# A change to a kernel

A Trainium2 kernel in Tile. Each change is traced through the code before it is run; then its result is given, and at the end why.

## The inputs

From the reference program:

~~~python
D_MODEL = 1024
BATCH = 1
SEQ = 1024
DEPTH = 1
CHUNK = 64
N_LEFT_CHUNKS = 8
HEAD_DIM = 64
N_HEADS_A = 8
N_HEADS_B = 8
WIDTH_A = N_HEADS_A * HEAD_DIM
WIDTH_B = N_HEADS_B * HEAD_DIM
MIX_WIDTH = WIDTH_A + WIDTH_B
MAX_REL = 128
Q_BLOCK = 128
D_FF = 2816
CONV_WIDTH = 3
EPS = 1e-6
NEG_INF = -1e30
kernel_name = "hybrid_chunked_stickbreaking_convffn"
_drawn_inputs = setup_inputs
def setup_inputs(seed: int = 0) -> dict:
    key = jax.random.key(seed)
    ks = jax.random.split(key, 16)
    f32 = jnp.float32
    x = jax.random.normal(ks[0], (BATCH, SEQ, D_MODEL), f32)
    norm1_g = 1.0 + 0.02 * jax.random.normal(ks[1], (DEPTH, D_MODEL), f32)
    w_in = jax.random.normal(ks[2], (DEPTH, D_MODEL, 3 * MIX_WIDTH), f32) * D_MODEL ** -0.5
    rel_bias = 0.1 * jax.random.normal(ks[3], (DEPTH, N_HEADS_A, 2 * MAX_REL + 1), f32)
    norm_a_g = 1.0 + 0.02 * jax.random.normal(ks[4], (DEPTH, WIDTH_A), f32)
    norm_b_g = 1.0 + 0.02 * jax.random.normal(ks[5], (DEPTH, WIDTH_B), f32)
    w_out = jax.random.normal(ks[6], (DEPTH, MIX_WIDTH, D_MODEL), f32) * MIX_WIDTH ** -0.5
    norm2_g = 1.0 + 0.02 * jax.random.normal(ks[7], (DEPTH, D_MODEL), f32)
    w_ffn_in = jax.random.normal(ks[8], (DEPTH, D_MODEL, 2 * D_FF), f32) * D_MODEL ** -0.5
    conv_w = jax.random.normal(ks[9], (DEPTH, CONV_WIDTH, 2 * D_FF), f32) * CONV_WIDTH ** -0.5
    conv_b = 0.01 * jax.random.normal(ks[10], (DEPTH, 2 * D_FF), f32)
    w_ffn_out = jax.random.normal(ks[11], (DEPTH, D_FF, D_MODEL), f32) * D_FF ** -0.5
    final_g = 1.0 + 0.02 * jax.random.normal(ks[12], (D_MODEL,), f32)
    return {"x": x, "norm1_g": norm1_g, "w_in": w_in, "rel_bias": rel_bias,
            "norm_a_g": norm_a_g, "norm_b_g": norm_b_g, "w_out": w_out,
            "norm2_g": norm2_g, "w_ffn_in": w_ffn_in, "conv_w": conv_w,
            "conv_b": conv_b, "w_ffn_out": w_ffn_out, "final_g": final_g}
def setup_inputs(seed=0):
    import zlib
    import numpy as np
    out = dict(_drawn_inputs(seed))
    spreads = {}
    factors = {'norm_a_g': 5.319, 'norm_b_g': 5.129, 'norm2_g': 5.023, 'conv_b': 8.0, 'final_g': 2.887}
    for name, (base, spread) in spreads.items():
        noise = np.random.default_rng([zlib.crc32(name.encode()), seed]).standard_normal(out[name].shape)
        drawn = base * np.exp(spread * noise) if base else spread * noise
        out[name] = __import__('jax').numpy.asarray(drawn.astype(out[name].dtype))
    for name, factor in factors.items():
        out[name] = (out[name] * factor).astype(out[name].dtype)
    return out
~~~

## The kernel

This version passes the check below. Parts that the changes do not touch are left out, as marked.

~~~python
from contextlib import ExitStack, contextmanager
import concourse.bass as bass
import concourse.tile as tile
from concourse import mybir
from concourse._compat import with_exitstack
from concourse.masks import make_identity
F32 = mybir.dt.float32
F32R = mybir.dt.float32r
BF16 = mybir.dt.bfloat16
AF = mybir.ActivationFunctionType
ALU = mybir.AluOpType
AX = mybir.AxisListType
P = 128
T = 1024
D = 1024
KT = 8
G = 2
GW = 512
FF = 2816
NF = FF // P
EPS = 1e-6
NEG = -1e30
EMAX = float(2.0 ** 60)
K_ORDER = (tuple(range(8)), (0, 4, 1, 5, 2, 6, 3, 7))
RING = 7
POOL_I = (0, 3, 6)
T_SLOTS = {
    "t2": ("s0", "s1", "s2", "s3"), "t3": ("s11", "s6", "x0", "x1"), "t4": ("x2", "x4", "x5", "h0"),
}
CHUNKS = (range(5), range(5, 10))
LAST = ((0, 3), (3, 6), (6, 8))
POOLD = (2, 6)
POOLM = (2,)
RATE_B, LEAD_B = 32.0, 8.0
RATES_A, LEAD_A = (27.0, 27.0, 27.5, 28.5), 4.0
DRAIN = 1.6
PAUSE = 0.66
LATE = 3
SQ_LAG = 2
WARM = 10
TAIL_A = (6, 8, 4)
# ... lines 42 to 44 left out
C_N = 216
def r32(ap):
    return ap.bitcast(F32)
# ... lines 48 to 60 left out
):
    nc = tc.nc
    V, S, PE, GP = nc.vector, nc.scalar, nc.tensor, nc.gpsimd
    cp = ctx.enter_context(tc.tile_pool(name="cp", bufs=1))
    wp = ctx.enter_context(tc.tile_pool(name="wp", bufs=2))
    ps = ctx.enter_context(tc.tile_pool(name="ps", bufs=2, space=bass.MemoryType.PSUM))
    dp = ctx.enter_context(tc.tile_pool(name="dp", bufs=1, space=bass.MemoryType.DRAM))
    pools = {}
    @contextmanager
    def stage(name):
        with tc.tile_pool(
            name=f"{name}p", bufs=2, space=bass.MemoryType.PSUM, reuse_waits="tile"
        ) as pools["psum"]:
            with tc.tile_pool(name=f"{name}s", bufs=2, reuse_waits="tile") as pools["sbuf"]:
                yield
    def big(name):
        return pools["psum"].tile([P, 2 * GW], F32, tag="big", name=name)
    def zbank(name):
        return pools["psum"].tile([P, GW], F32, tag="z", name=name, bufs=4)
    def med(name):
        return ps.tile([P, GW], F32, tag="med", name=name)
    def pj(name):
        return ps.tile([P, GW], F32, tag="pj", name=name)
    def one(tag, name, dt=F32, shape=(P, T), pool=cp):
        return pool.tile(list(shape), dt, tag=tag, name=name)
    cst = one("cst", "cst", shape=(P, C_N))
    nc.scalar.dma_start(cst, consts)
    def c1(off):
        return cst[:, off : off + 1]
# ... lines 90 to 96 left out
    tmpc = tmp_pool.enter_context(tc.tile_pool(name="tp", bufs=1)).tile([P, 2 * P], F32, tag="tmpc", name="tmpc")
# ... lines 98 to 122 left out
    def sub(out, a, b, eng=None):
        (eng or V).tensor_tensor(out=out, in0=a, in1=r32(b), op=ALU.subtract)
    def split(hi, lo, src, eng=None):
        S.copy(hi, src)
        sub(lo, src, hi, eng)
    def weights(src, name, pool=wp, tags=("wh", "wl"), eng=None, raw=None, lo_eng=None, bufs=None):
        if raw is None:
            raw = wp.tile([P, D], F32, tag="wr", name=f"{name}_r", bufs=1)
        if src is not None:
            (eng or nc.sync).dma_start(raw, src)
        hi = pool.tile([P, D], F32R, tag=tags[0], name=f"{name}_h", bufs=bufs)
        lo = pool.tile([P, D], F32R, tag=tags[1], name=f"{name}_l", bufs=bufs)
        split(hi, lo, raw, lo_eng)
        return hi, lo
    def rows(g):
        return slice(g * GW, (g + 1) * GW)
    def mm3(outs, wh, wl, sl, mh, ml, first, last, groups=(0, 1)):
        for i, (w, t) in enumerate(((wh, mh), (wh, ml), (wl, mh))):
            for o, g in zip(outs, groups):
                PE.matmul(
                    o, w[:, sl], t[:, rows(g)],
                    start=first and i == 0, stop=last and i == 2,
                )
    def cols(k):
        return slice(k * P, (k + 1) * P)
    def root(r, sums, width):
        S.activation(r, sums, AF.Sqrt, bias=eps, scale=1.0 / width)
        V.reciprocal(r, r)
    def totals(sums, nc_, name):
        o = med(f"{name}_ms")
        for n, s in enumerate(sums):
            for c in range(nc_):
                PE.matmul(
                    o[:, 2 * c : 2 * c + 2], s[:, cols(c)], ones[:, :2],
                    start=n == 0 and c == 0, stop=n == len(sums) - 1, skip_group_check=True,
                )
        return o[:, : 2 * nc_].rearrange("p (c u) -> p c u", u=2)[:, :, 0]
    def rstd(sums, c0, c1, width, rn, name):
        root(rn[:, c0:c1], totals(sums, c1 - c0, name), width)
    def across(ob, rn, c0, c1):
        for c in range(c0, c1):
            PE.transpose(ob[:, cols(c - c0)], rn[:, c : c + 1].to_broadcast([P, P]), ident)
    def spread(rn, c0, c1, rb, name):
        ob = med(f"{name}_rb")[:, : (c1 - c0) * P]
        across(ob, rn, c0, c1)
        S.copy(rb, ob)
    def hpair(k, name, tags=None):
        th, tl = tags or (f"h{k}", f"l{k}")
        return one(th, f"{name}h{k}", F32R), one(tl, f"{name}l{k}", F32R)
# ... lines 172 to 174 left out
    with tc.tile_pool(name="kp", bufs=2) as kp:
        rb1 = kp.tile([P, T], F32, tag="rb", name="rb1", bufs=1)
        def work(tag, name, dt=F32):
            return pools["sbuf"].tile([P, 2 * GW], dt, tag=tag, name=name)
        def half_work(tag, name, dt=F32, bufs=4):
            return pools["sbuf"].tile([P, GW], dt, tag=tag, name=name, bufs=bufs)
        def slot(k, name, dt=F32):
            return one(f"x{k}", name, dt, pool=cp if k < 8 else kp) if k < 8 else kp.tile(
                [P, T], dt, tag=f"x{k}", name=name, bufs=1
            )
# ... lines 185 to 188 left out
        zero = kp.tile([P, 2 * GW], BF16, tag="tmp", name="zero")
        V.memset(zero, 0.0)
        warm = pj("warm")
        for _ in range(WARM):
            PE.matmul(warm, zero[:, :P], zero[:, :GW], start=True, stop=True)
        def preload(src, name, tag, pool=wp, tags=("wh", "wl"), bufs=None):
            return weights(src, name, pool, tags, raw=work(tag, f"{name}_r"), bufs=bufs)
        halves = (slice(0, GW), slice(GW, T))
        raw = work("wa", "q0_r")
        pre = {12: (wp.tile([P, D], F32R, tag="wh", name="q0_h"), wp.tile([P, D], F32R, tag="wl", name="q0_l"))}
# ... lines 199 to 204 left out
        def enter(k, r):
            a, b, t = hh[k][:, r], hl[k][:, r], xin[k][:, r]
            S.activation(a, t, AF.Copy, scale=c1(C_G1 + k))
            V.scalar_tensor_tensor(
                out=b, in0=t, scalar=c1(C_G1 + k), in1=r32(a), op0=ALU.mult, op1=ALU.subtract
            )
        def square(k):
            t = xin[k]
            if k % 2:
                GP.tensor_tensor(out=t, in0=t, in1=t, op=ALU.mult)
            else:
                S.activation(t, t, AF.Square)
            if k < 2:
                sums.append(t)
            else:
                V.tensor_tensor(out=sums[k % 2], in0=sums[k % 2], in1=t, op=ALU.add)
# ... lines 221 to 240 left out
        V.tensor_tensor(out=sums[0], in0=sums[0], in1=sums[1], op=ALU.add)
        pre[0] = preload(w_v[0], "v0_0", "wa", kp, ("y1", "y2"), 1)
        pre[1] = preload(w_v[1], "v0_1", "wb", kp, ("x10", "x11"), 1)
        def project(ct, outs, name):
            wh, wl = weights(w_in[ct], name, lo_eng=GP)
            for g in range(G):
                for k in range(KT):
                    mm3(outs[g : g + 1], wh, wl, cols(k), hh[k], hl[k], k == 0, k == KT - 1, (g,))
                    yield 0.65
        def scaled(o, g, scale, name):
            f = kp.tile([P, GW], F32, tag="tmp", name=f"{name}_f{g}")
            V.scalar_tensor_tensor(
                out=f, in0=o, scalar=scale, in1=rb1[:, rows(g)], op0=ALU.mult, op1=ALU.mult
            )
            return f
        A, B = slice(0, 64), slice(64, 128)
        qk_of, v_of = {}, {}
        def stack_q(n, outs):
            s = 6 * (n % 2)
            qa, qb = slot(s, f"qa{n}", F32R), slot(s + 1, f"qb{n}", F32R)
            for g in range(G):
                f, r = scaled(outs[g], g, 0.125, f"q{n}"), rows(g)
                S.copy(qa[A, r], f[A, :])
                S.copy(qb[B, r], f[B, :])
                sub(qa[B, r], f[A, :], qa[A, r])
                sub(qb[A, r], f[B, :], qb[B, r])
                yield
            qk_of[n] = [qa, qb]
# ... lines 269 to 310 left out
        def project_v(n):
            u0 = 2 * (n // 2)
            us = [pre[i] if n == 0 else weights(w_v[u0 + i], f"v{n}_{i}", lo_eng=GP) for i in range(2)]
            for i in range(2):
                v_of[n + i] = kp.tile([P, T], F32, tag="v", name=f"v{n + i}", bufs=4)
# ... lines 316 to 337 left out
        HS = (A, B)
        class BlockB:
            def __init__(self, n, g, j):
                self.n, self.g, self.j, self.nm = n, g, j, f"b{n}_{g}_{j}"
                self.d = j - 4 * g
                self.c0 = 0 if self.d < 0 else min(self.d, 2) * P
                self.w = GW - self.c0
                self.cost = self.w / 4864
# ... lines 346 to 376 left out
            def suffix(self):
# ... lines 378 to 382 left out
                pair = pool.tile([P, 2 * GW], F32, tag=tag, name=f"a{nm}", bufs=1)
# ... lines 384 to 396 left out
                if j > 0:
                    self.e = kp.tile([P, GW], F32, tag="eb", name=f"e{nm}")
# ... lines 399 to 416 left out
        def load_bias(p):
            bias = kp.tile([P, 2, 2 * P], F32, tag="eb", name=f"bias{p}")
            nc.sync.dma_start(bias, toep[:, 2 * p : 2 * p + 2, :])
            for h in range(2):
                V.tensor_scalar(
                    out=bias[:, h, :], in0=bias[:, h, :], scalar1=c1(C_TB + 2 * p + h),
                    scalar2=None, op0=ALU.subtract,
                )
                GP.memset(bias[0:64, h, 192:256], NEG)
            return bias
        class BlockA:
            def __init__(self, p, i):
                self.p, self.i, self.n = p, i, p + 4
                self.nk = min(i + 1, 5)
                self.j0 = i + 1 - self.nk
                self.cost = self.nk / 30
                self.pr = [None, None]
            def scores(self, h):
# ... lines 435 to 455 left out
                st = kp.tile([P, 4], F32, tag="st", name=f"st{nm}", bufs=4)
# ... lines 457 to 460 left out
                pr = pools["sbuf"].tile([P, 5 * P], F32, tag="ws", name=f"p{nm}", bufs=3)
# ... lines 462 to 471 left out
            def turn(self, h):
                nk, nm = self.nk, f"a{self.p}_{self.i}"
                m = min(nk, 4)
                if h == 0:
                    self.pt = pools["sbuf"].tile([P, 10, P], F32, tag="pt", name=f"pt{nm}")
# ... lines 477 to 485 left out
            def output(self):
                p, i, nk, j0 = self.p, self.i, self.nk, self.j0
                v = v_of[self.n]
                if i % 4 == 0:
                    yq_of[p] = kp.tile([P, GW], F32, tag="sq", name=f"yq{p}_{i}", bufs=1)
# ... lines 491 to 501 left out
                if i == 3:
                    yh[p] = kp.tile([P, T], F32R, tag=f"y{p}", name=f"yh{p}", bufs=1)
                    if p < 2:
                        yl[p] = work("wq", f"yl{p}", F32R)
                    else:
                        yl[p] = kp.tile([P, T], F32R, tag="v", name=f"yl{p}", bufs=4)
# ... lines 508 to 514 left out
        x2, yh, yl, yb_of, yq_of, bias_of = {}, {}, {}, {}, {}, {}
        rbb_of, sq_of = {}, {}
        def gained(i, y, rb, g):
            r = rows(g)
            V.scalar_tensor_tensor(
                out=y, in0=y, scalar=c1(C_GY + i), in1=rb[:, r], op0=ALU.mult, op1=ALU.mult
            )
            split(yh[i][:, r], yl[i][:, r], y, GP)
        def spread_b():
            rbb = kp.tile([P, T], F32, tag="v", name="rbb", bufs=4)
            for g in range(G):
                spread(rn2, 4 * g, 4 * g + 4, rbb[:, rows(g)], f"nb_{g}")
            return rbb
        def prepare_b(rbb, g):
            for i in range(4, 8):
                if g == 0:
                    yh[i], yl[i] = hpair(i, "y")
                y = kp.tile([P, GW], F32, tag="tmp", name=f"yb{i}_{g}")
                nc.sync.dma_start(y, spill[i - 4][:, rows(g)])
                gained(i, y, rbb, g)
                yield PAUSE
        def out_part(wh, wl, base, d, g, name):
            o = pj(f"{name}_{d}_{g}")
            for k in range(base, base + 4):
                off = (k - base) * 256 + (d % 2) * P
                mm3([o], wh, wl, slice(off, off + P), yh[k], yl[k], k == base, k == base + 3, (g,))
                if k < base + 3:
                    yield 0.65
            if base == 0:
                f = kp.tile([P, GW], F32, tag="tmp", name=f"{name}f_{d}_{g}")
                V.tensor_tensor(out=f, in0=o, in1=rba[:, rows(g)], op=ALU.mult)
                o = f
            V.tensor_tensor(out=x2[d][:, rows(g)], in0=x2[d][:, rows(g)], in1=o, op=ALU.add)
            yield 0.65
        def out_b(dps, before_g1=()):
            for dp in dps:
                wh, wl = weights(w_out[dp], f"wob{dp}")
                ds = (2 * dp, 2 * dp + 1)
                for d in ds:
                    x2[d] = one(X2_TAGS[d], f"x2_{d}")
                    nc.sync.dma_start(x2[d], xT[d])
                for g in range(G):
                    if g == 1 and dp == dps[0]:
                        yield from before_g1
                    for d in ds:
                        yield from out_part(wh, wl, 4, d, g, "pb")
# ... lines 561 to 582 left out
        at = {"qk": -1, "av": -1}
# ... lines 584 to 601 left out
        def run(amount):
            done[0] -= amount
            while done[0] < 0:
                c = next(fill, None)
                if c is None:
                    done[0] = 0.0
                    return
                done[0] += c
        def need(n):
            def missing():
                return len(qk_of.get(n, ())) < 6 or n not in v_of
            while missing():
                c = next(fill)
                if c is not None:
                    done[0] += c
                elif missing():
                    raise RuntimeError("the filler waits for attention that waits for it")
        spill = [dp.tile([P, T], F32, tag=f"s{n}", name=f"spill{n}") for n in range(4)]
        x2_d = [dp.tile([P, T], F32, tag=f"x2{d}", name=f"x2d{d}") for d in range(KT)]
        with stage("b"):
# ... lines 622 to 625 left out
            for b in range(len(blocks) + 2):
                cur = blocks[b] if b < len(blocks) else None
                step = (cur.cost * RATE_B if cur else DRAIN) / 3
                if cur:
                    if cur.g == 0 and cur.j == 0:
                        need(cur.n)
                        yb_of[cur.n] = kp.tile([P, T], F32, tag=f"y{(0, 1, 2, 1)[cur.n]}", name=f"y{cur.n}", bufs=1)
# ... lines 633 to 640 left out
                if 0 <= b - 2 < len(blocks):
                    o = blocks[b - 2]
                    o.output()
                    if o.g == 1 and o.j == 7:
                        n, y = o.n, yb_of[o.n]
                        at["av"] = n
                        nc.sync.dma_start(spill[n], y)
                        for g in range(G):
                            S.activation(y[:, rows(g)], y[:, rows(g)], AF.Square)
                        if n:
                            GP.tensor_tensor(out=yb_of[0], in0=yb_of[0], in1=y, op=ALU.add)
                run(step)
        a_stage = stage("a")
        a_stage.__enter__()
        blocks = [BlockA(p, i) for p in range(4) for i in range(KT)]
        run(LEAD_A)
        def add_last(g):
            a = rn3[:, 4 * g : 4 * g + 4]
            V.tensor_tensor(out=a, in0=a, in1=totals([yq_of[3]], 4, f"na{g}"), op=ALU.add)
        bias_of[0] = load_bias(0)
        for b in range(len(blocks) + 2):
# ... lines 662 to 665 left out
            if b == len(blocks):
                at["qk"] = 7
            if cur and cur.i == 0:
                n, p = cur.n, cur.p
                at["qk"] = n - 1
                need(n)
            if b in (2, 3):
                g = b - 2
                V.tensor_copy(
                    rn2[:, 4 * g : 4 * g + 4], totals([yb_of[0][:, rows(g)]], 4, f"nb_{g}")
                )
                if g == 1:
# ... lines 678 to 683 left out
            if cur and cur.p == 3 and cur.i in (3, 4):
                g = cur.i - 3
                V.tensor_copy(
                    rn3[:, 4 * g : 4 * g + 4], totals([sq_of[0][:, rows(g)]], 4, f"na_{g}")
                )
            if ending and ending.p == 3 and ending.i == 4:
                add_last(0)
            for h in range(2):
# ... lines 692 to 694 left out
                if ending and h == 0:
                    ending.output()
                    if ending.i == 7:
                        at["av"] = ending.n
                    if ending.i % 4 == 3:
                        p, r = ending.p, rows(ending.i // 4)
                        yq = yq_of[p]
                        if p == 0:
                            if ending.i == 3:
                                sq_of[0] = kp.tile([P, T], F32, tag="y3", name="sq_a", bufs=1)
# ... lines 705 to 714 left out
        for _ in range(TAIL_A[0]):
            next(fill, None)
        add_last(1)
        root(rn3, rn3, 512)
        rba = kp.tile([P, T], F32, tag="rb", name="rba", bufs=1)
        for _ in range(TAIL_A[1]):
            next(fill, None)
        for g in range(G):
            for _ in range(TAIL_A[2]):
                next(fill, None)
            spread(rn3, 4 * g, 4 * g + 4, rba[:, rows(g)], f"na_{g}")
        for _ in fill:
            pass
        def norm_part(d, r, accs, pool, name):
            x2_part(x2, d, r, accs, pool, name)
        def x2_part(x2, d, r, accs, pool, name, sq=None):
            own = KT - len(accs)
            if d == 0 or d > own:
                S.activation(accs[max(d - own, 0)], x2[d][:, r], AF.Square)
            else:
                if sq is None:
                    sq = pool.tile([P, GW], F32, tag="sq", name=f"{name}_sq{d}", bufs=1)
                sq = sq[:, : r.stop - r.start]
                S.activation(sq, x2[d][:, r], AF.Square)
                GP.tensor_tensor(out=accs[0], in0=accs[0], in1=sq, op=ALU.add)
        wa = [
            weights(w_out[4 + dp], f"woa{dp}", pool, (hi, lo), bufs=bufs)
            for dp, (pool, hi, lo, bufs) in enumerate((
                (wp, "wh", "wl", None), (wp, "wh", "wl", None),
                (kp, "x8", "x9", 1), (kp, "x10", "x11", 1),
            ))
        ]
        acc0 = kp.tile([P, 2 * GW], F32, tag="v", name="n2_acc0", bufs=4)
        accs = {0: [acc0[:, rows(i)] for i in range(2)]}
        hp2 = [None] * KT
        def second_norm(g):
            r = rows(g)
            rstd(accs[g], 4 * g, 4 * g + 4, D, rn1, f"n2_{g}")
            yield
            ob = med(f"n2_{g}_rb")
            across(ob, rn1, 4 * g, 4 * g + 4)
            for k in K_ORDER[g]:
                if g == 0:
                    hp2[k] = hpair(k, "h2", H2_TAGS.get(k))
                f = x2[k][:, r]
                V.scalar_tensor_tensor(
                    out=f, in0=f, scalar=c1(C_G2 + k), in1=ob, op0=ALU.mult, op1=ALU.mult
                )
                split(hp2[k][0][:, r], hp2[k][1][:, r], f)
                yield
        own_order = tc.manual_schedule(engines={V.engine, S.engine, GP.engine})
        norms = [second_norm(g) for g in range(G)]
        up_w = {}
        def first_weights(ct):
            up_w[ct] = weights(None, f"up{ct}", raw=up_r[ct])
        for g in range(G):
            if g == 1:
                at1 = wp.tile([P, 2 * GW], F32, tag="wr", name="n2_at1", bufs=1)
                accs[1] = [at1[:, rows(i)] for i in range(2)]
                up_r = {ct: kp.tile([P, D], F32, tag="v", name=f"up{ct}_r", bufs=4) for ct in (0, NF)}
                for ct in (0, NF):
                    nc.sync.dma_start(up_r[ct], w_up[ct])
                own_order.__enter__()
            for d in range(KT):
                for _ in out_part(*wa[d // 2], 0, d, g, "pa"):
                    pass
                nc.sync.dma_start(x2_d[d][:, rows(g)], x2[d][:, rows(g)])
                norm_part(d, rows(g), accs[g], kp, f"n2_{g}")
                for _ in range((0, (1, 1, 1, 1, 1, 1, 1, 2)[d])[g]):
                    next(norms[0])
                if g == 1 and d == 4:
                    first_weights(0)
        first_weights(NF)
        a_stage.__exit__(None, None, None)
    with stage("ffn"):
        fp = pools["sbuf"]
        lo, hi = halves
        def at(slot, name, dt=F32):
            pool = wp if slot == "wr" else fp if slot[0] == "s" else cp
            return pool.tile([P, T], dt, tag=slot, name=name, bufs=1)
        def minus(out, a, b, eng):
            eng.tensor_tensor(out=out, in0=a, in1=b, op=ALU.subtract)
        def plus(out, a, b, eng):
            eng.tensor_tensor(out=out, in0=a, in1=b, op=ALU.add)
        def piece(src, name, eng=None):
            h, l = [fp.tile([P, GW], F32R, tag=t, name=f"{name}{t}", bufs=RING) for t in ("ph", "pl")]
            split(h, l, src, eng)
            return h, l
        def conv(ct, o, t):
            S.activation(t, o, AF.Identity, bias=c1(C_CB + ct), scale=c1(C_W2 + ct))
            for lag, c in ((1, C_W1), (2, C_W0)):
                V.scalar_tensor_tensor(
                    out=t[:, lag:], in0=o[:, : T - lag], scalar=c1(c + ct),
                    in1=t[:, lag:], op0=ALU.mult, op1=ALU.add,
                )
        act_d = [dp.tile([P, T], F32, tag=f"a{f}", name=f"act{f}") for f in range(NF)]
        tt, up_p, up_raw = {}, {}, {}
        scratch = [at(f"s{12 + i}", f"scr{i}") for i in range(2)]
        RAWS = (("s4", "s5"), ("wr", "x3"))
        def load_up(f):
            up_raw[f] = [at(t, f"up{ct}_r") for t, ct in zip(RAWS[f % 2], (f, NF + f))]
            for t, ct in zip(up_raw[f], (f, NF + f)):
                nc.sync.dma_start(t, w_up[ct])
        def prepare_up(f):
            g, v = up_raw.pop(f)
            wh, wl = [wp.tile([P, D], F32R, tag=t, name=f"up{f}{t}") for t in ("wh", "wl")]
            split(wh, wl, g, V)
            p = up_p[f] = {"a11": (wh[:, lo], wl[:, lo]), "a12": (wh[:, hi], wl[:, hi])}
            if f == 3:
                yield
            e = V if f < 4 else GP
            plus(v[:, lo], v[:, lo], v[:, hi], e)
            minus(g[:, lo], v[:, lo], g[:, lo], e)
            minus(g[:, hi], g[:, hi], g[:, lo], V)
            if f == 2:
                p["s4"] = piece(g[:, hi], f"us4_{f}")
            p["s2"] = piece(g[:, lo], f"us2_{f}", e)
            if f < 4:
                yield
            minus(g[:, lo], v[:, hi], g[:, lo], V)
            p["s3"] = piece(g[:, lo], f"us3_{f}", e)
            if f > 3:
                yield
            p["s1"] = piece(v[:, lo], f"us1_{f}", e)
            if f > 2:
                yield
            p["a22"] = piece(v[:, hi], f"ua22_{f}", e)
            yield
            if f > 2:
                p["s4"] = piece(g[:, hi], f"us4_{f}", e)
                yield
        def raw_t1(k):
            return scratch[k // 2][:, halves[k % 2]]
        def combine(what, k):
            a, b, t1 = x2[k], x2[k + 4], raw_t1(k)
            if what == "t2":
                minus(t1, a[:, hi], a[:, lo], V)
                minus(a[:, hi], b[:, hi], a[:, hi], V)
                minus(b[:, hi], b[:, hi], t1, V)
            if what == "t4":
                minus(b[:, lo], b[:, lo], b[:, hi], V)
            src = {"t2": b[:, hi], "t3": a[:, hi], "t4": b[:, lo]}[what]
            t = tt[what, k] = at(T_SLOTS[what][k], f"{what}_{k}", F32R)
            S.copy(t[:, lo], src)
            return lambda: sub(t[:, hi], src, t[:, lo])
        def combine_all(what):
            low = None
            for k in range(4):
                nxt = combine(what, k)
                if low:
                    low()
                low = nxt
            low()
        def right(what, k):
            if (what, k) in tt:
                t = tt[what, k]
                return t[:, lo], t[:, hi]
            pair, r = {
                "b11": (hp2[k], lo), "t1": (hp2[k], hi), "b21": (hp2[k + 4], lo),
                "b22": (hp2[k + 4], hi),
            }[what]
            return pair[0][:, r], pair[1][:, r]
        def product(o, f, left, what, start=True):
            wh, wl = up_p[f].pop(left)
            for k in range(4):
                bh, bl = right(what, k)
                for i, (w, t) in enumerate(((wh, bh), (wh, bl), (wl, bh))):
                    PE.matmul(
                        o, w[:, cols(k)], t, start=start and k == 0 and i == 0,
                        stop=k == 3 and i == 2, skip_group_check=True,
                    )
        def finish(f, cg, cv):
            gt, vt = at("s9", f"gt{f}"), at(("s10", "l0")[f % 2], f"vt{f}")
            conv(f, cg, gt)
            conv(NF + f, cv, vt)
            S.activation(gt, gt, AF.Silu)
            V.tensor_tensor(out=vt, in0=vt, in1=gt, op=ALU.mult)
            nc.sync.dma_start(act_d[f], vt)
        def up_first():
            o = {(g, ct): zbank(f"u{ct}_{g}") for g in range(G) for ct in (0, NF)}
            c = {f: (at("s7", f"cg{f}"), at("s8", f"cv{f}")) for f in (0,)}
            raws = [at(t, f"up1_r{i}") for i, t in enumerate(("s9", "s10"))]
            for t, ct in zip(raws, (1, NF + 1)):
                nc.sync.dma_start(t, w_up[ct])
            load_up(2)
            w1 = [[], []]
            def weights1(n):
                w1[n] += [piece(raws[n][:, r], f"up1_{n}{i}") for i, r in enumerate(halves)]
            def plain(o, w, k, g, first, last, r=None):
                wh, wl = w
                for i, (a, t) in enumerate(((wh, 0), (wh, 1), (wl, 0))):
                    PE.matmul(
                        o, a[:, cols(k if r is None else r)], hp2[k][t][:, rows(g)],
                        start=first and i == 0, stop=last and i == 2,
                    )
            n = 0
            for ct in (0, NF):
                for k in range(KT):
                    if n == 4:
                        next(norms[1])
                        weights1(0)
                    if 7 <= n <= 14:
                        next(norms[1])
                    plain(o[0, ct], up_w[ct], k, 0, k == 0, k == KT - 1)
                    n += 1
                S.copy(c[0][ct // NF][:, lo], o[0, ct])
            for i, k in enumerate(K_ORDER[1]):
                for ct in (0, NF):
                    plain(o[1, ct], up_w[ct], k, 1, i == 0, i == KT - 1)
            weights1(1)
            combine_all("t2")
            for ct in (0, NF):
                S.copy(c[0][ct // NF][:, hi], o[1, ct])
            nxt = prepare_up(2)
            next(nxt)
            finish(0, *c[0])
            combine_all("t3")
            c[1] = (at("s7", "cg1"), at("s8", "cv1"))
            for n, bank in enumerate((med, pj)):
                os = [bank(f"u1_{n}{g}") for g in range(G)]
                for k in range(KT):
                    for g in range(G):
                        plain(os[g], w1[n][k // 4], k, g, k == 0, k == KT - 1, k % 4)
                for g in range(G):
                    S.copy(c[1][n][:, rows(g)], os[g])
                if n == 0:
                    next(nxt)
            return c[1]
        def up_second(nxt, before):
            f = 2
            a, x = (zbank(f"u2_{n}") for n in ("a", "x"))
            p1 = fp.tile([P, GW], F32, tag="eb", name="p1_2", bufs=1)
            product(a, f, "a11", "b11")
            S.copy(p1, a)
            for k in range(4):
                split(hp2[k][0][:, hi], hp2[k][1][:, hi], raw_t1(k))
            combine_all("t4")
            product(x, f, "s4", "b22")
            product(a, f, "a12", "b21", False)
            u2, u3, u4 = scratch[0][:, lo], scratch[1][:, lo], scratch[1][:, hi]
            next(nxt)
            finish(1, *before)
            cg, cv = at("s7", f"cg{f}"), at("s8", f"cv{f}")
            S.copy(cg[:, lo], a)
            b = med("u2_b")
            product(b, f, "s2", "t2")
            plus(u2, p1, b, V)
            next(nxt)
            c = pj("u2_c")
            product(c, f, "s3", "t3")
            plus(u3, u2, c, V)
            next(nxt)
            e = zbank("u2_e")
            product(e, f, "s1", "t1")
            plus(cv[:, hi], u3, e, V)
            plus(u4, u2, e, V)
            next(nxt)
            d = pj("u2_d")
            product(d, f, "a22", "t4")
            plus(cv[:, lo], u3, d, V)
            plus(cg[:, hi], u4, x, V)
            next(nxt)
            finish(f, cg, cv)
        def up_pair(f, after):
            cg, cv = at("s7", f"cg{f}"), at("s8", f"cv{f}")
            r = halves[f % 2]
            u2, u3 = scratch[0][:, r], scratch[1][:, r]
            a, e = zbank(f"u{f}_a"), zbank(f"u{f}_e")
            p1 = fp.tile([P, GW], F32, tag="eb", name=f"p1_{f}", bufs=1)
            product(a, f, "a11", "b11")
            S.copy(p1, a)
            after(0)
            b = med(f"u{f}_b")
            product(b, f, "s2", "t2")
            plus(u2, p1, b, V)
            after(1)
            c = pj(f"u{f}_c")
            product(c, f, "s3", "t3")
            plus(u3, u2, c, V)
            after(2)
            product(e, f, "s1", "t1")
            plus(cv[:, hi], u3, e, V)
            after(3)
            product(a, f, "a12", "b21", False)
            S.copy(cg[:, lo], a)
            after(4)
            d = pj(f"u{f}_d")
            product(d, f, "a22", "t4")
            plus(cv[:, lo], u3, d, V)
            after(5)
            product(e, f, "s4", "b22", False)
            plus(cg[:, hi], u2, e, V)
            finish(f, cg, cv)
            after(6)
        dn_raw, where, n_piece, halves_of = {}, {}, [0], {}
        def load_down(p, what, slot):
            f = 2 * p + what // 2
            t = at(slot, f"dr{p}_{what}")
            nc.sync.dma_start(t, act_d[f] if what % 2 else w_dn[f])
            dn_raw[p, what], where[p, what] = t, slot
        def high(src, name):
            n = n_piece[0] % (RING + 4)
            n_piece[0] += 1
            if n < RING:
                h, l = [fp.tile([P, GW], F32R, tag=t, name=f"{name}{t}", bufs=RING) for t in ("ph", "pl")]
            else:
                if (n - RING) % 2 == 0:
                    halves_of[0] = [
                        wp.tile([P, D], F32R, tag=t, name=f"{name}{t}") for t in ("wh", "wl")
                    ]
                h, l = [t[:, halves[(n - RING) % 2]] for t in halves_of[0]]
            S.copy(h, src)
            return h, l
        def prepare_down(entry):
# ... lines 1029 to 1034 left out
            elif i == 1:
                a, b = w0[:, hi], x0[:, lo]
                plus(a, a, w1[:, hi], V)
                minus(b, x0[:, hi], b, V)
            elif i == 2:
                a, b = w1[:, lo], x1[:, lo]
                minus(w0[:, lo], w0[:, hi], w0[:, lo], V)
            elif i == 3:
                a, b = w1[:, lo], x1[:, hi]
                minus(a, a, w0[:, lo], V)
            elif i == 4:
                a, b = w0[:, hi], x0[:, hi]
                minus(a, w1[:, hi], w0[:, lo], V)
                minus(b, x1[:, hi], b, V)
            elif i == 5:
                a, b = w0[:, lo], x1[:, hi]
                minus(b, b, x0[:, lo], V)
            else:
                a, b = w1[:, hi], x1[:, lo]
                minus(b, b, x1[:, hi], V)
            ready_p = dn_p[entry] = [high(b, f"dx{nm}"), high(a, f"dw{nm}")]
            yield
# ... lines 1057 to 1059 left out
            yield
        dn_p, x2n, u2n, bank = {}, [None] * KT, [], {}
        def banks(which):
            n = len(bank)
            if which:
                return [med(f"dm{n}_{i}") for i in range(2)] + [pj(f"dj{n}_{i}") for i in range(2)]
            return [zbank(f"dz{n}_{i}") for i in range(4)]
        def collect(c, i, o, m):
            if i in (0, 5):
                u = u2n[m // 2][:, halves[m % 2]]
                if (c, i) == (0, 0):
                    S.copy(u, o[m])
                else:
                    plus(u, u, o[m], V)
            else:
                x, r = {1: (4, hi), 2: (0, lo), 3: (0, hi), 4: (4, hi), 6: (4, lo)}[i]
                plus(x2n[x + m][:, r], x2n[x + m][:, r], o[m], V)
        def spread_u2(d, r, m):
            u = u2n[m // 2][:, halves[m % 2]]
            plus(x2n[d + m][:, r], x2n[d + m][:, r], u, V)
        entries = [(c, i, p) for c, ps_ in enumerate(CHUNKS) for i in range(7) for p in ps_]
        ready = iter([(i, p) for _, i, p in entries])
        steps = {}
        def step_down():
            e = next(ready, None)
            now = prepare_down(e) if e else None
            if now:
                next(now)
            if "low" in steps:
                next(steps.pop("low"))
            if now:
                steps["low"] = now
        late = []
        early = [("x2", "x4"), ("x5", "h0"), ("s7", "s8"), ("s9", "s10")]
        waiting = []
        def freed(i, p):
            if p < 5:
                free = {5: (1, 0), 6: (3, 2)}.get(i, ())
                if i == 6 and p:
                    return
                for n in free:
                    if waiting:
                        load_down(*waiting.pop(0), where[p, n])
            elif i == 5 and p in (5, 6):
                f = 2 * NP + p - 5
                last_x[f] = [at(where[p, n], f"lx{f}_{n}", F32R) for n in (1, 0)]
                late.append(lambda f=f: split(*last_x[f], last_raw[f][1]))
        NP = 10
        last_w, last_x, last_raw = {}, {}, {}
        def load_last():
            for n, f in enumerate((2 * NP, 2 * NP + 1)):
                last_raw[f] = [at(where[1 + n, k], f"lr{f}_{k}") for k in (2, 3)]
                for t, src in zip(last_raw[f], (w_dn[f], act_d[f])):
                    nc.sync.dma_start(t, src)
                last_w[f] = [at(where[3 + n, k], f"lw{f}_{k}", F32R) for k in (2, 3)]
                late.append(lambda f=f: split(*last_w[f], last_raw[f][0]))
        def last_down(chunk, x2):
            accs = [
                at(where[1 + i // 2, 2 + i % 2], f"n3_acc{i}") for i in range(4)
            ]
            res = [
                at(where[7, i], f"res{i}").rearrange("p (d t) -> p d t", d=4) for i in range(2)
            ]
            sqs = [at(where[8, i], f"n3_sq{i}") for i in range(2)]
            def final(c0, c_end):
                sl = slice(c0 * P, c_end * P)
                rstd([a[:, sl] for a in accs], c0, c_end, D, rn2, f"n3_{c0}")
                yield
                n = (c_end - c0) * P
                ob = zbank(f"n3_{c0}_rb")[:, :n]
                across(ob, rn2, c0, c_end)
                rb = fp.tile([P, GW], F32, tag="eb", name=f"n3_{c0}_rbs", bufs=1)[:, :n]
                S.copy(rb, ob)
                pool_d = POOLD if c_end == KT else POOLM
                for d in sorted(range(KT), key=lambda d: d not in pool_d):
                    x = x2[d][:, sl]
                    y = res[d // 4][:, d % 4, :] if c_end == KT else x
                    if d in pool_d:
                        GP.tensor_tensor(out=y, in0=x, in1=rb, op=ALU.mult)
                    else:
                        V.scalar_tensor_tensor(
                            out=y, in0=x, scalar=c1(C_GF + d), in1=ob, op0=ALU.mult, op1=ALU.mult
                        )
                    if c_end < KT:
                        nc.sync.dma_start(outT[d][:, sl], y)
                    if d not in pool_d:
                        yield
            def go(steps):
                for _ in range(steps):
                    while todo and next(todo[0], 1):
                        todo.pop(0)
            todo = []
            for c0, c_end in LAST:
                sl = slice(c0 * P, c_end * P)
                for d in range(KT):
                    o = (med if d % 2 else pj)(f"dnl_{d}_{c0}")[:, : (c_end - c0) * P]
                    for n, f in enumerate(chunk):
                        (wh, wl), (xh, xl) = last_w[f], last_x[f]
                        for i, (w, t) in enumerate(((wh, xh), (wh, xl), (wl, xh))):
                            PE.matmul(
                                o, w[:, cols(d)], t[:, sl], start=n == 0 and i == 0,
                                stop=n == len(chunk) - 1 and i == 2,
                            )
                    V.tensor_tensor(out=x2[d][:, sl], in0=x2[d][:, sl], in1=o, op=ALU.add)
                    x2_part(x2, d, sl, [a[:, sl] for a in accs], None, f"n3_{c0}", sqs[d % 2][:, :GW])
                    if d in (POOLD if c_end == KT else POOLM):
                        S.activation(x2[d][:, sl], x2[d][:, sl], AF.Copy, scale=c1(C_GF + d))
                    if d > 0:
                        go(2 if d == KT - 1 else 1)
                todo.append(final(c0, c_end))
            go(20)
            for i in range(2):
                nc.sync.dma_start(outT[4 * i : 4 * i + 4, :, sl].rearrange("d p t -> p d t"), res[i])
        before = up_first()
        load_up(3)
        nxt = prepare_up(3)
        up_second(nxt, before)
        own_order.__exit__(None, None, None)
        for f in range(3, NF):
            load = f + 1 < NF
            if load:
                load_up(f + 1)
                nxt = prepare_up(f + 1)
                def after(n, nxt=nxt):
                    if n in (0, 1, 3, 4):
                        next(nxt)
            else:
                for n, slot in enumerate(("wr", "x3", "s4", "s5")):
                    load_down(0, n, slot)
                def after(n):
                    if n == 1:
                        for p, slots in ((1, ("s0", "s1")), (2, ("s2", "s3"))):
                            for k in range(2):
                                load_down(p, k, slots[k])
# ... lines 1194 to 1204 left out
            up_pair(f, after)
        u2n += [at(f"s{12 + i}", f"u2_{i}") for i in range(2)]
        for d, slot in enumerate(("h4", "l4", "h5", "l5", "h6", "l6", "h7", "l7")):
            x2n[d] = at(slot, f"x2n{d}")
        step_down()
        for d in (4, 5, 6, 7, 0, 1, 2, 3):
            nc.sync.dma_start(x2n[d], x2_d[d])
        down_order = tc.manual_schedule(engines={V.engine, S.engine, GP.engine})
        down_order.__enter__()
        for n, (c, i, p) in enumerate(entries):
            ps_ = CHUNKS[c]
            if p == ps_[0]:
                if i == 2:
                    bank[c, i] = bank[c, 0]
                elif i in (3, 6):
                    bank[c, i] = bank[c, i - 2]
                else:
                    bank[c, i] = banks((i in (0, 2, 4)) == (c == 0))
                if (c, i) == (0, 2):
                    waiting += [(q, k) for q in range(5, 10) for k in (0, 1)]
                    for pair in early:
                        for slot in pair:
                            load_down(*waiting.pop(0), slot)
                    waiting += [(q, 2) for q in range(5, 10)] + [(q, 3) for q in range(5, 10)]
                if (c, i) == (1, 0):
                    load_last()
            o = bank[c, i]
            (xh, xl), (wh, wl) = dn_p.pop((i, p))
            for m in range(4):
                for j, (w, t) in enumerate(((wh, xh), (wh, xl), (wl, xh))):
                    PE.matmul(
                        o[m], w[:, cols(m)], t,
# ... lines 1237 to 1239 left out
            for _ in range(2 if n < len(entries) - 5 else 5):
                if late:
                    late.pop(0)()
            step_down()
            if p == ps_[-1]:
                late[:0] = [lambda c=c, i=i, o=o, m=m: collect(c, i, o, m) for m in range(4)]
                if (c, i) == (1, 5):
                    late += [
                        lambda d=d, r=r, m=m: spread_u2(d, r, m)
                        for d, r in ((4, lo), (0, hi), (4, hi)) for m in range(4)
                    ]
        for do in late:
            do()
        down_order.__exit__(None, None, None)
        with tc.manual_schedule(engines={V.engine, GP.engine}):
            last_down([2 * NP, 2 * NP + 1], x2n)
    pe_order.__exit__(None, None, None)
def _layout(inputs):
    import numpy as np
    def a(name):
        return np.asarray(inputs[name])
    def cols(v):
        return v.reshape(-1, P).T
    def tiles(w):
        k, n = w.shape
        return w.reshape(k // P, P, n // P, P).transpose(2, 1, 0, 3).reshape(n // P, P, k)
    w_in = a("w_in")[0]
# ... lines 1267 to 1280 left out
    return {
# ... lines 1282 to 1287 left out
        "w_up": tiles(a("w_ffn_in")[0]),
        "w_dn": a("w_ffn_out")[0].reshape(NF, P, D),
    }
def kernel(**inputs):
# ... lines 1292 to 1296 left out
    for name, v in _layout(inputs).items():
        v = _np.ascontiguousarray(v)
        arrays[f"in_{name}_dram"] = v
        args.append(
            nc.dram_tensor(f"in_{name}_dram", v.shape, mybir.dt.from_np(v.dtype), kind="ExternalInput").ap()
        )
    out = nc.dram_tensor("out_0_dram", (KT, P, T), F32, kind="ExternalOutput").ap()
# ... lines 1304 to 1308 left out
~~~

## The check

Each version is built for the chip and then run in the instruction-level simulator with its race detector on. The run must end, and the outputs must be finite and agree with the reference within bounds. A version can fail by a data race, a semaphore race, a deadlock, NaN or inf, wrong values, a read of memory that it has not written, or a refusal by the build. The simulator fills memory that was never written with NaN and refuses most reads of bytes that still belong to an earlier tile. Tile gives a tile its slot at its first write; tiles of one tag take their slots in the order in which the code first writes them, while other ready work may be reordered; a deadlock over slots is found when the kernel is built.

## Change 1, to the kernel above

~~~diff
--- before.py
+++ after.py
@@ -762,7 +762,6 @@
                 )
                 split(hp2[k][0][:, r], hp2[k][1][:, r], f)
                 yield
-        own_order = tc.manual_schedule(engines={V.engine, S.engine, GP.engine})
         norms = [second_norm(g) for g in range(G)]
         up_w = {}
         def first_weights(ct):
@@ -774,6 +773,9 @@
                 up_r = {ct: kp.tile([P, D], F32, tag="v", name=f"up{ct}_r", bufs=4) for ct in (0, NF)}
                 for ct in (0, NF):
                     nc.sync.dma_start(up_r[ct], w_up[ct])
+                loads_order = tc.manual_schedule(engines={nc.sync.engine})
+                loads_order.__enter__()
+                own_order = tc.manual_schedule(engines={V.engine, S.engine, GP.engine})
                 own_order.__enter__()
             for d in range(KT):
                 for _ in out_part(*wa[d // 2], 0, d, g, "pa"):
@@ -817,30 +819,36 @@
                 nc.sync.dma_start(t, w_up[ct])
         def prepare_up(f):
             g, v = up_raw.pop(f)
-            wh, wl = [wp.tile([P, D], F32R, tag=t, name=f"up{f}{t}") for t in ("wh", "wl")]
-            split(wh, wl, g, V)
-            p = up_p[f] = {"a11": (wh[:, lo], wl[:, lo]), "a12": (wh[:, hi], wl[:, hi])}
-            if f == 3:
+            p = up_p[f] = {}
+            e = V if f < 5 else GP
+            def first():
+                wh, wl = [wp.tile([P, D], F32R, tag=t, name=f"up{f}{t}") for t in ("wh", "wl")]
+                split(wh, wl, g, V)
+                p["a11"], p["a12"] = (wh[:, lo], wl[:, lo]), (wh[:, hi], wl[:, hi])
+            first()
+            if f == 4:
                 yield
-            e = V if f < 4 else GP
             plus(v[:, lo], v[:, lo], v[:, hi], e)
             minus(g[:, lo], v[:, lo], g[:, lo], e)
+            if f > 4:
+                p["s2"] = piece(g[:, lo], f"us2_{f}", e)
             minus(g[:, hi], g[:, hi], g[:, lo], V)
-            if f == 2:
+            if f == 3:
                 p["s4"] = piece(g[:, hi], f"us4_{f}")
-            p["s2"] = piece(g[:, lo], f"us2_{f}", e)
-            if f < 4:
+            if f < 5:
+                p["s2"] = piece(g[:, lo], f"us2_{f}")
+            if f == 4:
                 yield
             minus(g[:, lo], v[:, hi], g[:, lo], V)
             p["s3"] = piece(g[:, lo], f"us3_{f}", e)
-            if f > 3:
+            if f > 4:
                 yield
             p["s1"] = piece(v[:, lo], f"us1_{f}", e)
-            if f > 2:
+            if f > 3:
                 yield
             p["a22"] = piece(v[:, hi], f"ua22_{f}", e)
             yield
-            if f > 2:
+            if f > 3:
                 p["s4"] = piece(g[:, hi], f"us4_{f}", e)
                 yield
         def raw_t1(k):
@@ -851,19 +859,19 @@
                 minus(t1, a[:, hi], a[:, lo], V)
                 minus(a[:, hi], b[:, hi], a[:, hi], V)
                 minus(b[:, hi], b[:, hi], t1, V)
-            if what == "t4":
-                minus(b[:, lo], b[:, lo], b[:, hi], V)
             src = {"t2": b[:, hi], "t3": a[:, hi], "t4": b[:, lo]}[what]
             t = tt[what, k] = at(T_SLOTS[what][k], f"{what}_{k}", F32R)
             S.copy(t[:, lo], src)
             return lambda: sub(t[:, hi], src, t[:, lo])
         def combine_all(what):
             low = None
+            for k in range(4 if what == "t4" else 0):
+                minus(x2[k + 4][:, lo], x2[k + 4][:, lo], x2[k + 4][:, hi], V)
             for k in range(4):
-                nxt = combine(what, k)
+                nxt = None if what == "t4" else combine(what, k)
                 if low:
                     low()
-                low = nxt
+                low = nxt or combine(what, k)
             low()
         def right(what, k):
             if (what, k) in tt:
@@ -925,25 +933,40 @@
             combine_all("t2")
             for ct in (0, NF):
                 S.copy(c[0][ct // NF][:, hi], o[1, ct])
-            nxt = prepare_up(2)
-            next(nxt)
+            raws2 = up_raw.pop(2)
             finish(0, *c[0])
+            w2 = [weights(None, "up2", raw=raws2[0])]
             combine_all("t3")
-            c[1] = (at("s7", "cg1"), at("s8", "cv1"))
-            for n, bank in enumerate((med, pj)):
+            def product_1(n, bank):
                 os = [bank(f"u1_{n}{g}") for g in range(G)]
                 for k in range(KT):
                     for g in range(G):
                         plain(os[g], w1[n][k // 4], k, g, k == 0, k == KT - 1, k % 4)
                 for g in range(G):
                     S.copy(c[1][n][:, rows(g)], os[g])
+            c[1] = (at("s7", "cg1"), at("s8", "cv1"))
+            product_1(0, med)
+            w2.append(weights(None, f"up{NF + 2}", raw=raws2[1]))
+            load_up(3)
+            combine_all("t4")
+            product_1(1, pj)
+            finish(1, *c[1])
+            nxt = prepare_up(3)
+            c[2] = (at("s7", "cg2"), at("s8", "cv2"))
+            for n in range(2):
+                os = [zbank(f"u2_{n}{g}") for g in range(G)]
+                for k in range(KT):
+                    for g in range(G):
+                        plain(os[g], w2[n], k, g, k == 0, k == KT - 1)
                 if n == 0:
                     next(nxt)
-            return c[1]
+                for g in range(G):
+                    S.copy(c[2][n][:, rows(g)], os[g])
+            return c[2]
         def up_second(nxt, before):
-            f = 2
-            a, x = (zbank(f"u2_{n}") for n in ("a", "x"))
-            p1 = fp.tile([P, GW], F32, tag="eb", name="p1_2", bufs=1)
+            f = 3
+            a, x = (zbank(f"u3_{n}") for n in ("a", "x"))
+            p1 = fp.tile([P, GW], F32, tag="eb", name="p1_3", bufs=1)
             product(a, f, "a11", "b11")
             S.copy(p1, a)
             for k in range(4):
@@ -951,25 +974,25 @@
             combine_all("t4")
             product(x, f, "s4", "b22")
             product(a, f, "a12", "b21", False)
-            u2, u3, u4 = scratch[0][:, lo], scratch[1][:, lo], scratch[1][:, hi]
+            u2, u3, u4 = scratch[0][:, hi], scratch[1][:, hi], scratch[1][:, lo]
             next(nxt)
             finish(1, *before)
             cg, cv = at("s7", f"cg{f}"), at("s8", f"cv{f}")
             S.copy(cg[:, lo], a)
-            b = med("u2_b")
+            b = med("u3_b")
             product(b, f, "s2", "t2")
             plus(u2, p1, b, V)
             next(nxt)
-            c = pj("u2_c")
+            c = pj("u3_c")
             product(c, f, "s3", "t3")
             plus(u3, u2, c, V)
             next(nxt)
-            e = zbank("u2_e")
+            e = zbank("u3_e")
             product(e, f, "s1", "t1")
             plus(cv[:, hi], u3, e, V)
             plus(u4, u2, e, V)
             next(nxt)
-            d = pj("u2_d")
+            d = pj("u3_d")
             product(d, f, "a22", "t4")
             plus(cv[:, lo], u3, d, V)
             plus(cg[:, hi], u4, x, V)
@@ -1171,11 +1194,11 @@
             for i in range(2):
                 nc.sync.dma_start(outT[4 * i : 4 * i + 4, :, sl].rearrange("d p t -> p d t"), res[i])
         before = up_first()
-        load_up(3)
-        nxt = prepare_up(3)
+        load_up(4)
+        nxt = prepare_up(4)
         up_second(nxt, before)
         own_order.__exit__(None, None, None)
-        for f in range(3, NF):
+        for f in range(4, NF):
             load = f + 1 < NF
             if load:
                 load_up(f + 1)
@@ -1251,6 +1274,7 @@
         for do in late:
             do()
         down_order.__exit__(None, None, None)
+        loads_order.__exit__(None, None, None)
         with tc.manual_schedule(engines={V.engine, GP.engine}):
             last_down([2 * NP, 2 * NP + 1], x2n)
     pe_order.__exit__(None, None, None)
~~~

### Trace

1. The hunks, in order:
 - `own_order` is created inside the `g == 1` branch, beside a new `loads_order` on the sync engine, exited after `down_order`.
 - `prepare_up`: thresholds move by one pair. Tags `wh`/`wl` (bufs 2), `ph`/`pl` (7).
 - `combine`/`combine_all`: the `t4` subtractions move ahead of the copies, and each `low()` precedes the next copy.
 - `up_first`: pair 2 becomes a plain product with four `z` banks. `load_up(3)`, `combine_all("t4")`, `finish(1, *c[1])` and `prepare_up(3)` move in. It returns `c[2]`.
 - `up_second`: `f = 3`, new names, scratch halves swapped. Its lines `combine_all("t4")` and `finish(1, *before)` are context, unchanged.
 - Driver: `load_up(4)`, `prepare_up(4)`, loop from 4.

2. Order objects. `own_order.__enter__()` follows its creation in the same branch, and `own_order.__exit__` still follows `up_second`. `loads_order` surrounds the sync DMAs from there to the down phase. Loads are then held in written order. Does an early load wait on something later? `load_up(2)` into `s4`,`s5` is written in `up_first` as before. `load_up(3)` into `wr`,`x3` follows `finish(0)`, whose store needs only earlier work. The `wr` tile `n2_at1` was last read by the `norms[1]` statistics. Nothing there closes a cycle.

3. `wh`/`wl` slots. The last four users are `up_w[0]`, `up_w[NF]`, `w2[0]`, `w2[1]`, then pair 3, then pair 4. `w2[0]` takes the slot of `up_w[0]`, whose matmuls are all written earlier. `w2[1]` takes that of `up_w[NF]`, likewise finished. Pair 3 takes `w2[0]`'s at `next(nxt)` after the `n == 0` products. Pair 4 takes `w2[1]`'s inside `up_second`. No wait points forward.

4. The piece ring. `weights1(0)` and `weights1(1)` make pieces 0 to 3. `prepare_up(3)` has no yield until after `a22`, so it makes 4 to 8 (s4, s2, s3, s1, a22). Pieces 7 and 8 reuse 0 and 1, which only `product_1(0)` reads. Pair 4 makes s2 = 9 (over 2), s3 = 10 (over 3), s1 = 11 (over 4, s4 of pair 3, already multiplied), a22 = 12 (over 5, s2 of pair 3), s4 = 13 (over 6, s3 of pair 3). Each old piece's product precedes the corresponding `next`.

5. Yields. For f = 4: before `plus`, after s2, after s1, after a22, after s4, five in all. `up_second` calls `next(nxt)` five times. For f = 5: after s3, s1, a22, s4, four, matching `after` at 0, 1, 3, 4. The counts agree.

6. PSUM. The four `u2_` banks reuse the four `u{ct}_{g}` banks, evacuated by the `S.copy` lines to `c[0]`. `a`, `x` of pair 3 reuse banks read by the copies into `c[2]`. Those copies follow `next(nxt)`, whose scalar work waits for no matmul later than those of n = 0. Each bank holds one 512-column fp32 output, the 2 KiB the Trainium skill gives for a bank on its PSUM page.

7. How often does `combine_all("t4")` now run? Once in `up_first` after `load_up(3)`, once in `up_second` after the `hp2` splits. For k = 0 the first call does `x2[4].lo = x2[4].lo - x2[4].hi`. The second does it again, since `minus` works in place. The result is `lo - 2*hi`, and `right("t4", k)` returns the second tile for all pairs from 3 on. The Strassen-like product `a22 * t4` is then wrong. This is a value fault if the build gets that far.

8. Which stores does `act_d` get? `finish(0, *c[0])`, `finish(1, *c[1])`, `finish(1, *before)` with `before = c[2]`, then `finish(f, ...)` with f = 3 and 4 to 21. `act_d[2]` has no writer. `load_down(1, 1, "s1")` reads `act_d[2 * 1 + 0]`, thus `act_d[2]`. That is a read of DRAM never written. It too is certain if the program is built.

9. Can the doubled `t4` be scheduled at all? The slots are `T_SLOTS["t4"] = ("x2", "x4", "x5", "h0")`, each `bufs=1` in `cp`. What held them before? `X2_TAGS` and `H2_TAGS` are probably in lines 42 to 44, left out, so the holders have to be inferred. In the passing code `hp2[0..7]` are all read after `t4` is made (`b11`, `t1`, `b21`, `b22`), so no `hp2` tile can sit in x2, x4, x5 or h0. Likewise x0, x1 (`t3`), x3 (`load_up(3)`) and l0 (`finish(1)`) hold no `hp2` tile.

10. The `cp` family seen in the text is x0 to x7, h0 to h7, l0 to l7, 24 tags. Eight `hp2` pairs take 16. The eight tags barred to them are exactly x0, x1, x2, x3, x4, x5, h0, l0, and eight `x2` tiles have to live somewhere. The reuse order fits `x2[0]` to `x2[7]` in that order: x0 and x1 are retaken by `t3_2`, `t3_3` after `t3_0`, `t3_1` consumed `x2[0]`, `x2[1]`. x4, x5, h0 are retaken by `t4_1`, `t4_2`, `t4_3` after `x2[4]`, `x2[5]`, `x2[6]` are consumed. The new order, `low()` before the next copy, also suits this.

11. Follow the slots under that placement. In `up_first`, `S.copy(t[:, lo], src)` for k = 1 is the first write of the new x4 tile. It has to wait until the old tile, `x2[4]`, is released, which needs all its accessors. These now include `minus(x2[4][:, lo], ...)` and `S.copy` of the second `combine_all("t4")` in `up_second`. Those belong to the same manual order on V and S (`own_order`), after the first copy. The copy waits for instructions behind it on its own ordered engine. That is a cycle.

12. A second path: `finish(1, *c[1])` takes l0 for `vt` in `up_first`. If l0 holds `x2[7]`, its release waits for the second `t4` as well, while `conv` stands ahead of it in V and S order. The same cycle appears even if single tags in step 10 are permuted among the eight. Only a placement of the `x2[4..7]` tiles wholly outside x4, x5, h0, l0 and x3 would escape.

13. Scratch: `raw_t1(k)` holds t1 in both scratch tiles until the splits of `up_second`. Pair 2 as a plain product never writes scratch, and `u2`, `u3`, `u4` are written after the splits. That use is sound.

14. Weighing. A slot cycle is found while the kernel is built, before the unwritten `act_d[2]` or the wrong `t4` could show. It rests on inferred tags, though the count of 24 supports it closely. The forecast is a deadlock over slots. Failing that, the unwritten read of `act_d[2]` would be met next.

Verdict before the run: it deadlocks (chance of passing: 2 in 100).

### Result

The version deadlocked.

~~~text
DeadlockException: Deadlock detected!
Tile t4_1_7091 (needed by I-7092, InstTensorCopy from kernel.py::864) is waiting for a slot of tag 'x4' of pool 'cp' (bufs=1); all of that tag's slots are held by x2_4_6112.
If the tiles on a line above must be live at the same time, raise bufs= for their tag or give some of them another tag.
  line 1328, in kernel: with tile.TileContext(nc, schedule_with_timeline_sim=True) as tc:
~~~

## Trying a fix

Step 11 names this cycle: `t4_1` waits for tag `x4`, `bufs=1`, held by `x2_4`, which the leftover `combine_all("t4")` in `up_second` still uses. That call must go, since `up_first` needs the early one. Step 8's leftover must become `finish(2, *before)`.

~~~diff
--- before.py
+++ after.py
@@ -972,10 +972,9 @@
             for k in range(4):
                 split(hp2[k][0][:, hi], hp2[k][1][:, hi], raw_t1(k))
-            combine_all("t4")
             product(x, f, "s4", "b22")
             product(a, f, "a12", "b21", False)
             u2, u3, u4 = scratch[0][:, hi], scratch[1][:, hi], scratch[1][:, lo]
             next(nxt)
-            finish(1, *before)
+            finish(2, *before)
             cg, cv = at("s7", f"cg{f}"), at("s8", f"cv{f}")
             S.copy(cg[:, lo], a)
~~~

With one `t4` pass, `x2_4` has its last use in `low()` before `t4_1` is written, and each difference is taken once. `finish(2, *before)` fills `act_d[2]` and takes `s10` instead of `l0`. The piece ring, five calls of `next(nxt)` and PSUM banks agree. The remaining risk is `loads_order`, which fixes sync loads through the down phase, partly in left-out lines; this weighs less than the counts that close. Chance of passing: 88 in 100.

The patched version passed the check.

The patched version passed, so building, race checks and values hold; it was not run on a chip. The patch cures the fault: the early `combine_all("t4")` stays, and no order is added. The try's claim that `up_first` needs the early call is an inference: `finish(1, *c[1])` there takes `l0`, which would wait for a late `t4` only if one of `x2[4]` to `x2[7]` sits in `l0`, and the tags are set in left-out lines. `finish(2, *before)` mends a separate fault, but neither edit was tested alone. The risk that the forecast saw in `loads_order`, partly over left-out lines, did not show.

## Why change 1 failed

A slot is released only after every access to its tile; this comes from Tile's release model. The starting kernel was safe because `t4` was built only once, in `up_second`. There the one access to `x2[4]` written after the `S.copy` for k = 1 is the `sub` of `low()` for k = 0, which runs on the vector engine and does not wait for that copy.

On a chip. The build stops while the instructions are being ordered, so no program exists and nothing reaches a chip.

The trace in hindsight. Step 11 decided it. Step 12's "Only a placement of the `x2[4..7]` tiles wholly outside x4, x5, h0, l0 and x3 would escape" is incomplete as a list of the tags that close the cycle: it lacks x2, which `t4_0` takes, and x0 and x1, which `t3_2` and `t3_3` take. Step 1's "each `low()` precedes the next copy" holds for `t4` only; for `t2` and `t3` the next copy is still written before `low()`. Steps 9 and 10 inferred the tags from left-out lines; the message settles only `x2_4` in `x4`, while the other seven placements stay unconfirmed. The `lo - 2*hi` of step 7 and the unwritten `act_d[2]` of step 8 follow from the code but were not run; the patched version has neither. The counts of steps 4 and 5, pieces 0 to 13 and five and four yields, hold.

To carry over. When a change moves a step that rewrites tiles in place and takes over their slots to an earlier function, check that the old call is gone and that the pair index passed to the store moved with its data.
